# A change to a kernel

A Trainium2 kernel in raw Bass. Each change is traced through the code before it is run; then its result is given, and at the end why.

## The inputs

From the reference program:

~~~python
D_MODEL = 1024
BATCH = 1
SEQ = 256
DEPTH = 2
N_MIXERS = 4
PLE_DIM = 256
ALPHA = (2 * DEPTH) ** 0.25
BETA_INIT = (8 * DEPTH) ** -0.25
LN_EPS = 1e-5
GM_CHUNK = 128
GM_WIDTH = 2 * D_MODEL
GM_GROUPS = 8
FOX_HEADS = 16
FOX_HEAD_DIM = D_MODEL // FOX_HEADS
FOX_BLOCK = 128
GDN_HEADS = 8
GDN_DK = 128
GDN_DV = 128
GDN_CONV = 4
GDN_CHUNK = 64
SSD_INNER = 2 * D_MODEL
SSD_HEAD_DIM = 64
SSD_HEADS = SSD_INNER // SSD_HEAD_DIM
SSD_GROUPS = 4
SSD_STATE = 128
SSD_CONV = 4
SSD_CHUNK = 64
D_FF = 3584
N_EXPERTS = 8
TOP_K = 2
N_LAYERS_PER_MIXER = tuple((DEPTH - m + N_MIXERS - 1) // N_MIXERS for m in range(N_MIXERS))
N_DENSE = (DEPTH + 1) // 2
N_MOE = DEPTH // 2
kernel_name = "hybrid_interleaved_gmlp_fox_gdn_ssd_moe"
~~~

The reference program's inputs, by name, type and shape:

~~~text
x: float32 [1, 256, 1024]
p: float32 [2, 1, 256, 256]
ln_g: float32 [2, 2, 1024]
ln_b: float32 [2, 2, 1024]
gm_w_in: float32 [1, 1024, 4096]
gm_b_in: float32 [1, 4096]
gm_ln_g: float32 [1, 2048]
gm_ln_b: float32 [1, 2048]
gm_w_s: float32 [1, 8, 128, 128]
gm_b_s: float32 [1, 8, 128]
gm_w_out: float32 [1, 2048, 1024]
fox_w_in: float32 [1, 1024, 3088]
fox_b_f: float32 [1, 16]
fox_w_out: float32 [1, 1024, 1024]
gdn_w_in: float32 [0, 1024, 4112]
gdn_conv_w: float32 [0, 4, 3072]
gdn_a_log: float32 [0, 8]
gdn_dt_bias: float32 [0, 8]
gdn_norm_g: float32 [0, 128]
gdn_w_out: float32 [0, 1024, 1024]
ssd_w_in: float32 [0, 1024, 5152]
ssd_conv_w: float32 [0, 4, 3072]
ssd_conv_b: float32 [0, 3072]
ssd_dt_bias: float32 [0, 32]
ssd_a_log: float32 [0, 32]
ssd_d: float32 [0, 32]
ssd_norm_g: float32 [0, 2048]
ssd_w_out: float32 [0, 2048, 1024]
ffn_w_gate: float32 [1, 1024, 3584]
ffn_w_up: float32 [1, 1024, 3584]
ffn_w_down: float32 [1, 3584, 1024]
moe_w_router: float32 [1, 1024, 8]
moe_w_gate: float32 [1, 8, 1024, 3584]
moe_w_up: float32 [1, 8, 1024, 3584]
moe_w_down: float32 [1, 8, 3584, 1024]
ple_w_gate: float32 [2, 1024, 1024]
ple_b_gate: float32 [2, 1024]
ple_w_proj: float32 [2, 256, 1024]
~~~

## The kernel

This version passes the check below. Parts that the changes do not touch are left out, as marked.

~~~python
from contextlib import ExitStack
import concourse.bass as bass
from concourse import mybir
F32 = mybir.dt.float32
F32R = mybir.dt.float32r
BF16 = mybir.dt.bfloat16
I32 = mybir.dt.int32
ALU = mybir.AluOpType
ACT = mybir.ActivationFunctionType
AX = mybir.AxisListType.X
P = 128
W = 512
RAW = 6
SPL = 3
RING = 14
CAP = 96
G3 = 32
LN_EPS = 1e-5
def build_trunk(nc, x, p, ln_g, ln_b, gm_w_in, gm_b_in, gm_ln_g, gm_ln_b, gm_w_s, gm_b_s, gm_w_out,
                fox_w_in, fox_b_f, fox_w_out, ffn_w_gate, ffn_w_up, ffn_w_down,
                moe_w_router, moe_w_gate, moe_w_up, moe_w_down, ple_w_gate, ple_b_gate, ple_w_proj, out):
    _, S, D = x.shape
    DEPTH = p.shape[0]
    PD = p.shape[3]
    T = S // P
    KD = D // P
# ... lines 27 to 29 left out
    H = fox_b_f.shape[1]
# ... lines 31 to 34 left out
    NJ = F // W
# ... lines 36 to 39 left out
    N_GIN = 2 * GW // W
# ... lines 41 to 49 left out
    G_EXP = G_BLK * NJ
# ... lines 51 to 53 left out
    assert G_EXP % RING == 0 and RING == RAW + 2 * SPL + 2 and ROUNDS * CAP >= S and CAP == 3 * G3
# ... lines 55 to 68 left out
    def at(name, shape, dt, offset=None):
# ... lines 70 to 72 left out
        if offset is None:
            offset = cursor[0]
            cursor[0] += (size + 31) // 32 * 32
        return nc.alloc_sbuf_tensor_at(name, shape, dt, offset=offset), offset + (size + 31) // 32 * 32
# ... lines 77 to 81 left out
    split = keep("split", [P, SPL, 2, 4, W], F32R)
    hth_at = cursor[0]
    hth = keep("hth", [P, KD, S], F32R)
    htl = keep("htl", [P, KD, S], F32R)
# ... lines 86 to 205 left out
    ps = [nc.alloc_psum_tensor(f"ps{i}", [P, W], F32) for i in range(8)]
# ... lines 207 to 210 left out
    streams = [dict(hi=sem(f"hi_split{i}"), lo=sem(f"lo_split{i}"), used=sem(f"used{i}"),
# ... lines 212 to 306 left out
    last_gate = sem("last_gate")
# ... lines 308 to 316 left out
    def o_chunk(p, which):
        if p < KD // 2:
            return (oth, otl)[which][:, p, :]
        return (hth, htl)[which][:, p, :]
    def place(g, which):
        return (g, (g + 1) % SPL) if which else (g % RAW, g % SPL)
# ... lines 323 to 333 left out
    def _(sp):
        g = [0]
        def load(src, by_rows=False):
# ... lines 337 to 339 left out
            if n >= RAW:
                sp.wait_ge(streams[0]["lo"], n - RAW + 1)
            dst = flat(raw[:, slot]) if by_rows else raw[:, slot]
            sp.dma_start(dst, src).then_inc(raw_landed[slot], 16)
        for i, nb in enumerate(GIN_ORDER):
            for half in range(2):
                if i == 0:
                    for m in range(T):
                        part = slice(half * W, (half + 1) * W)
# ... lines 349 to 360 left out
        def block_loads(first, g0, gate, up, j, skip=0):
            for n in range(skip, 4):
                wait_load(g0 + n, first + n, cols((gate, up)[n // 2], j * W, n % 2))
        def wait_load(gv, gs, src, by_rows=False):
            slot = gs % RAW
            sp.wait_ge(streams[0]["lo"], gv - RAW + 1)
            dst = flat(raw[:, slot]) if by_rows else raw[:, slot]
            sp.dma_start(dst, src).then_inc(raw_landed[slot], 16)
        def swiglu_loads(first, g0, gate, up, down, headed=False):
            block_loads(first, g0, gate, up, 0, 2 if headed else 0)
            with sp.Fori(1, NJ) as j:
                gj = sp.snap(g0 + 4 + (j - 1) * G_BLK)
# ... lines 373 to 375 left out
            for k in range(2):
                wait_load(g0 + G_EXP - 2 + k, first + G_EXP - 2 + k, rows(down, (NJ - 1) * W + k * 2 * P), True)
# ... lines 378 to 401 left out
        for n in range(N_RING):
            if n < RAW:
                sp.wait_ge(streams[0]["lo"], G_MOE - RAW + 1 + n)
# ... lines 405 to 424 left out
        for nb in range(2):
            for m in range(T):
                pieces = 2 if nb == 1 and m == T - 1 else 1
                for i in range(pieces):
                    sp.wait_ge(streams[1]["h"], 2 * T + 1 + nb * T + m + i)
                    part = slice(nb * W + i * (W // pieces), nb * W + (i + 1) * (W // pieces))
# ... lines 431 to 433 left out
    def _(pool):
# ... lines 435 to 486 left out
        def rest_lo(g, which=0):
            slot, ss = place(g, which)
            st = streams[which]
            if g:
                pool.wait_ge(st["lo"], g)
            pool.wait_ge(st["hi"], g + 1)
            pool.tensor_tensor(split[:, ss, 1], raw[:, slot], split[:, ss, 0].bitcast(F32), ALU.subtract).then_inc(st["lo"], 1)
# ... lines 494 to 520 left out
    def _(act):
        s0 = streams[0]
        def round_hi(g, which=0, times=1):
            slot, ss = place(g, which)
            st = streams[which]
            if which == 0:
                act.wait_ge(raw_landed[slot], 16 * (g // RAW + 1))
            else:
                act.wait_ge(raw_landed2[g], 16)
            if which and g < SPL:
                act.wait_ge(s0["used"], USED_TAIL + G_EXP - RING + RING_SLOT.index(RAW + 2 * ss) + 2)
            if g >= SPL:
                act.wait_ge(st["used"], g - SPL + 1)
            nc.scalar.copy(split[:, ss, 0], raw[:, slot]).then_inc(st["hi"], times)
        def round_at(gv, gs, rv):
            act.wait_ge(raw_landed[gs % RAW], rv * 16)
            act.wait_ge(s0["used"], gv - SPL + 1)
            nc.scalar.copy(split[:, gs % SPL, 0], raw[:, gs % RAW]).then_inc(s0["hi"], 1)
# ... lines 539 to 547 left out
        def ln_sqrt(k, which=0, m=slice(None)):
            act.wait_ge(streams[which]["var"], k)
            nc.scalar.activation(std[:, m], var[:, m], ACT.Sqrt).then_inc(streams[which]["std"], 1)
        def stream_hi(which=0):
            for q in range(2):
                for m in range(T):
                    tp_hi(stream_t(hth, q, m), W, which)
        def norm_sqrt(k, m, which=0):
            ln_sqrt((0 if which else 1 + (k - 1) * T) + m + 1, which, slice(m, m + 1))
        def tile_hi(m, which=0):
            for q in range(2):
                tp_hi(stream_t(hth, q, m), W, which)
        def chunk_hi_of(half, c):
            act.wait_ge(raw_landed[half] if c == 3 else chunk_landed[3 * half + c], 16)
            nc.scalar.copy(split[:, half, 0, c, :], raw[:, half, c, :]).then_inc(s0["hi"] if c == 3 else chunk_hi, 1)
        for m in range(T):
            tp_hi(stream_t(hth, 0, m))
        for c in range(2):
            chunk_hi_of(0, c)
        for m in range(T):
            tp_hi(stream_t(hth, 1, m))
# ... lines 569 to 572 left out
        for i in range(N_GIN):
            round_hi(2 * i + 2)
            round_hi(2 * i + 3)
# ... lines 576 to 581 left out
        for q in range(5):
            if q < 4:
                for m in range(T):
                    tp_hi(stream_t(hth, q % 2, m))
            if q >= 1:
                round_hi(G_GOUT + 2 * q, times=2 if q == 4 else 1)
# ... lines 588 to 591 left out
                if q < 4:
                    round_hi(G_GOUT + 2 * q + 1)
# ... lines 594 to 604 left out
        round_hi(g + 2)
        round_hi(g + 3)
        act.wait_ge(s0["used"], g + 2)
        silu(0)
        round_hi(g + 4)
# ... lines 610 to 631 left out
        assert g_last % SPL == (g + 4) % SPL and g_last % RAW == (g + 4) % RAW
        dense_block(NJ - 1, g_last, (g + 4) // RAW + NJ - 1)
        round_hi(g + G_EXP - 2)
# ... lines 635 to 638 left out
        act.wait_ge(s0["used"], g + G_EXP - SPL)
        for i in range(2):
            nc.scalar.copy(split[:, (g + G_EXP - 1) % SPL, 0, 2 * i:2 * i + 2, :],
# ... lines 642 to 647 left out
        def ple(which, g0, ready, last):
            st = streams[which]
            for nb in range(2):
                for k in range(2):
                    n = g0 + 2 + 2 * nb + k
                    if ready <= n < last:
                        round_hi(n, which)
# ... lines 655 to 660 left out
                if which == 0:
                    for m in range(T):
                        tp_hi(stream_t(hth, nb, m))
        round_hi(G_PLE)
        norm_sqrt(2, 0)
        tile_hi(0)
        round_hi(G_PLE + 1)
        round_hi(G_PLE + 2)
# ... lines 669 to 672 left out
        def small_out(times, bank, n, tok=slice(0, S)):
            act.wait_ge(small_full, times)
            nc.scalar.copy(small_t[0:n, tok], ps[bank][0:n, tok]).then_inc(small_copied, 1)
# ... lines 676 to 691 left out
        def attend(s):
# ... lines 693 to 695 left out
            if 1 <= s <= H:
# ... lines 697 to 700 left out
                for m, (a, b) in enumerate(((0, P), (P, 3 * P))):
                    nc.scalar.activation(prob[:, hd % 3, a:b], ps[2 + hd % 2][:, a:b], ACT.Exp,
                                         bias=nmax[:, hd % 2, m:m + 1], accum_out=rsum[:, hd % 3, m:m + 1])\
# ... lines 704 to 708 left out
        for i in range(3):
            round_hi(G_FIN + 2 * i + 2)
# ... lines 711 to 713 left out
            round_hi(G_FIN + 2 * i + 3)
# ... lines 715 to 720 left out
        round_hi(G_FIN + 8)
        round_hi(G_FIN + 9)
# ... lines 723 to 726 left out
        for i in (4, 5):
            round_hi(G_FIN + 2 * i + 2)
            attend(4 * i - 13)
            attend(4 * i - 12)
            round_hi(G_FIN + 2 * i + 3)
# ... lines 732 to 736 left out
        round_hi(G_FOUT + 2)
# ... lines 738 to 740 left out
        round_hi(G_FOUT + 3)
        attend(H + 3)
        round_hi(G_PROJ)
# ... lines 744 to 747 left out
        small_out(2, 2, NE, slice(0, P))
        tile_hi(1)
        small_out(3, 4, NE, slice(P, S))
# ... lines 751 to 776 left out
            act.dma_start(table[bass.ds(row, CAP), 3 * 2 * P:D].rearrange("(g p) n -> p g n", g=3),
                          y_out[CAP:P, b, :].rearrange("p (g n) -> p g n", g=3)).then_inc(y_stored[b], 16)
        def experts(r, blocks=range(NB)):
            used0, full0, store0, copy0, row0 = [0 if r is None else act.snap(r * n)
                                                 for n in (N_RING, 1, 32 * NE // 2, 2 * NE, NE * CAP)]
            for b in blocks:
                e, j = divmod(b, NJ)
                act.wait_ge(s0["used"], used0 + (G_MOE + gu_at(b) + 4))
                if r is None and b == 1:
                    act.wait_ge(e_hid, 1)
                nc.scalar.activation(m_sg[:, 0:2 * P].rearrange("p (q n) -> p q n", n=P),
                                     ps[hid_bank(r, b, 0)][:, :].rearrange("p (q x) -> p q x", x=2 * P)[:, :, 0:P],
                                     ACT.Silu).then_inc(e_silu, 1)
                nc.scalar.activation(m_sg[:, 2 * P:NQ], ps[hid_bank(r, b, 1)][:, 0:P], ACT.Silu).then_inc(e_silu, 1)
                if j == 0 and e:
                    store(e - 1, used0 + (G_MOE + down_at(b - 1) + 2),
                          None if r is None and e < 3 else store0 + 32 * ((e - 1) // 2),
                          copy0 + 2 * e, row0 + (1 + (e - 1) * CAP))
                if j == 1 and e == NE - 1:
                    act.wait_ge(st_full, full0 + 1)
                    nc.scalar.copy(sel_t[0:CAP, :], ps[4][0:CAP, 0:S]).then_inc(st_copied, 1)
        gathered(0)
        act.wait_ge(gap_ready, 1)
        nc.scalar.activation(gap[:, :], gap[:, :], ACT.Exp).then_inc(gap_exp, 1)
        for m in range(T):
            nc.scalar.mul(acc[:, m, :], h[:, m, :], ALPHA).then_inc(acc_init, 1)
        act.wait_ge(route_ready, 1)
        most = act.value_load(cnt_i[0:1, 0:1], min_val=0, max_val=S)
        experts(None, range(NB - 1))
        with act.If(most > CAP):
            experts(None, [NB - 1])
            with act.Fori(1, ROUNDS) as r:
                store(NE - 1, act.snap(G_MOE + r * N_RING), act.snap(r * (32 * NE // 2) - 32), act.snap(r * (2 * NE)),
                      act.snap(r * (NE * CAP) - (CAP - 1)))
                for m in range(T):
                    nc.scalar.copy(xh[:, m, :], h[:, m, :]).then_inc(xh_ready, 1)
                gathered(r)
                experts(r)
            act.wait_ge(s0["used"], USED_ALL)
            act.wait_ge(rows_added, 2 * T)
            for m in range(T):
# ... lines 818 to 828 stand in the diff
        tile_hi(0, 1)
        norm_sqrt(1, 1, 1)
        tile_hi(1, 1)
        ple(1, 0, 3, 4)
    @block.vector
    def _(dve):
        s0 = streams[0]
        step = [0, 0]
        def seq(ins, which=0):
            s = (dve_step, dve_step2)[which]
            step[which] += 1
            ins.then_inc(s, 1)
            dve.wait_ge(s, step[which])
        def rest_lo(g, which=0, times=1):
            slot, ss = place(g, which)
            st = streams[which]
            dve.wait_ge(st["hi"], g + 1)
            nc.vector.tensor_tensor(split[:, ss, 1], raw[:, slot], split[:, ss, 0].bitcast(F32), ALU.subtract)\
                .then_inc(st["lo"], times)
        def rest_at(gv, gs):
            dve.wait_ge(s0["hi"], gv + 1)
            nc.vector.tensor_tensor(split[:, gs % SPL, 1], raw[:, gs % RAW], split[:, gs % SPL, 0].bitcast(F32),
                                    ALU.subtract).then_inc(s0["lo"], 1)
        nt = [0, 0]
        def tp_lo(dst, hi, n=W, which=0):
            st = streams[which]
            dve.wait_ge(st["tp_hi"], nt[which] + 1)
            bank = ps[6 + nt[which] % 2]
            nc.vector.tensor_tensor(dst, bank[:, 0:n].rearrange("p (c t) -> p c t", t=P), hi.bitcast(F32),
                                    ALU.subtract).then_inc(st["tp_lo"], 1)
            nt[which] += 1
        def stream_t(dst, q, m):
            return dst[:, 4 * q:4 * q + 4, m * P:(m + 1) * P]
        def stream_lo(q, m, which=0):
            tp_lo(stream_t(htl, q, m), stream_t(hth, q, m), W, which)
        def ln_var(n_stats, which=0):
            for m in range(T):
                seq(nc.vector.bn_aggr(mv[:, m, :], stats[:, m, 0:n_stats, :].rearrange("p a b -> p (a b)")), which)
            nc.vector.tensor_scalar(var[:, :], mv[:, :, 1], LN_EPS, None, ALU.add)\
                .then_inc(streams[which]["var"], 1)
        def ln_rstd(k, which=0, m=slice(None)):
# ... lines 870 to 875 left out
        def centre(t, m, part, gain, which=0):
            return nc.vector.scalar_tensor_tensor(out=t[:, m, part], in0=t[:, m, part], scalar=mv[:, m, 0:1],
                                                  in1=gain, op0=ALU.subtract, op1=ALU.mult)
        def scale_bias(dst, t, m, part, bias):
            return nc.vector.scalar_tensor_tensor(out=dst[:, m, part], in0=t[:, m, part],
                                                  scalar=rstd[:, m:m + 1], in1=bias, op0=ALU.mult, op1=ALU.add)
        def acc_stats(m, half, which=0):
            seq(nc.vector.bn_stats(stats[:, m, half, :], acc[:, m, half * W:(half + 1) * W]), which)
        def norm(k, total, par, n, which=0, meanwhile=None):
            for m in range(T):
# ... lines 886 to 904 left out
                for half in range(2):
                    part = slice(half * W, (half + 1) * W)
                    seq(centre(acc, m, part, par[:, 2 * n, part]), which)
                    if half == 0:
                        ln_rstd((0 if which else 1 + (k - 1) * T) + m + 1, which, slice(m, m + 1))
# ... lines 910 to 912 left out
        def residual(k, g_end):
            def total(m, half):
# ... lines 915 to 918 left out
                part = slice(half * W, (half + 1) * W)
# ... lines 920 to 924 left out
        def chunk_lo_of(half, c):
# ... lines 926 to 929 left out
            nc.vector.tensor_tensor(split[:, half, 1, c, :], raw[:, half, c, :], split[:, half, 0, c, :].bitcast(F32),
                                    ALU.subtract).then_inc(s0["lo"] if c == 3 else chunk_lo, 1)
# ... lines 932 to 955 left out
        for i in range(N_GIN):
            rest_lo(2 * i + 2)
            rest_lo(2 * i + 3)
# ... lines 959 to 979 left out
            if i in (4, 5):
                m = i - 4
                for q in range(2):
                    part = slice(q * D, (q + 1) * D)
# ... lines 984 to 986 left out
            for m, q in {5: [(0, 0)], 6: [(0, 1), (1, 0), (1, 1)]}.get(i, []):
                part = slice(q * D, (q + 1) * D)
# ... lines 989 to 994 left out
        for q in range(1, 4):
            if q >= 2:
                rest_lo(G_GOUT + 2 * q - 2)
                rest_lo(G_GOUT + 2 * q - 1)
# ... lines 999 to 1001 left out
        rest_lo(G_GOUT + 6)
        dve.wait_ge(spare_hi, 1)
        nc.vector.tensor_tensor(spare[:, 1], raw[:, (G_FFN + 1) % RAW], spare[:, 0].bitcast(F32), ALU.subtract)
        rest_lo(G_GOUT + 7)
        rest_lo(G_FFN, times=2)
# ... lines 1007 to 1028 left out
        dve.wait_ge(s0["lo"], g + 2)
        rest_lo(g + 2)
        rest_lo(g + 3)
        rest_lo(g + 4)
# ... lines 1033 to 1038 left out
        def turn_rows(q):
            rows = slice(q * G3, (q + 1) * G3)
            blocks = hb[rows, :, :].rearrange("p m (c s n) -> p m c s n", s=4, n=G3)
            for s in range(4):
                to = turned_hb[s * G3:(s + 1) * G3, :, :].rearrange("p c (m t) -> p m c t", m=T)
                last = nc.vector.transpose(to[:, :, :, rows], blocks[:, :, :, s, :])
            return last
        def dense_block(j, gj):
            rest_at(gj + 1, g + 5)
            dve.wait_ge(hid_ready, j * T)
            turn_rows(0)
            turn_rows(1)
            rest_at(gj + 2, g + 6)
            turn_rows(2)
            turn_rows(3).then_inc(hb_turned, 1)
            rest_at(gj + 3, g + 7)
            dve.wait_ge(hb_hi, j)
            nc.vector.tensor_tensor(btl[:, :, :], turned_hb[:, :, :], bth[:, :, :].bitcast(F32), ALU.subtract)\
                .then_inc(hb_lo, 1)
            rest_at(gj + 4, g + 8)
            rest_at(gj + 5, g + 9)
            dve.wait_ge(silu_done, j * T + T)
            dve.wait_ge(s0["used"], gj + 4)
            dve.wait_ge(hb_turned, j)
            hid(j)
            rest_at(gj + 6, g + 10)
        with dve.Fori(1, NJ - 1) as j:
            gj = dve.snap(g + 4 + (j - 1) * G_BLK)
            dense_block(j, gj)
            parts((j - 1) * (2 * T - 1), gj + 4)
        g_last = g + 4 + (NJ - 2) * G_BLK
        assert g_last % SPL == (g + 4) % SPL and g_last % RAW == (g + 4) % RAW
        dense_block(NJ - 1, g_last)
        for i in range(2 * T):
            part_in(i, (NJ - 2) * (2 * T - 1), g_last + 4, 4 + i % 2)
            if i == 1:
                for m in range(T):
                    tp_lo(btl2[:, :, m * P:(m + 1) * P], bth2[:, :, m * P:(m + 1) * P])
        ss = (g + G_EXP - 1) % SPL
        for i in range(2):
            dve.wait_ge(s0["hi"] if i else down_hi, g + G_EXP if i else 1)
            nc.vector.tensor_tensor(split[:, ss, 1, 2 * i:2 * i + 2, :],
                                    raw[:, (g + G_EXP - 1) % RAW, 2 * i:2 * i + 2, :],
                                    split[:, ss, 0, 2 * i:2 * i + 2, :].bitcast(F32), ALU.subtract)\
                .then_inc(s0["lo"] if i else down_lo, 1)
# ... lines 1084 to 1095 stand in the diff
                    part = slice(nb * W + i * n, nb * W + (i + 1) * n)
                    nc.vector.tensor_tensor(sig[:, m, part], ps[2 * (1 - nb) + m][:, i * n:(i + 1) * n],
                                            ple_b[:, which, part], ALU.add).then_inc(st["gb"], 1)
                def gated(m, i=0, pieces=1):
                    n = W // pieces
                    part = slice(nb * W + i * n, nb * W + (i + 1) * n)
                    dve.wait_ge(st["gs"], nb * T + m + i + 1)
                    seq(nc.vector.tensor_tensor(sig[:, m, part], sig[:, m, part], pp[:, m, part], ALU.mult), which)
                    nc.vector.tensor_tensor(h[:, m, part], h[:, m, part], sig[:, m, part], ALU.add)\
                        .then_inc(st["h"], 1)
                if nb == 1 and which == 1:
                    dve.wait_ge(last_gate, 1)
                    bias(0)
                    gated(0)
                    dve.wait_ge(st["used"], g0 + 4)
                    for i in range(2):
                        bias(1, i, 2)
                    for i in range(2):
                        gated(1, i, 2)
                else:
                    dve.wait_ge(st["used"], g0 + 2 + 2 * nb)
                    for m in range(T):
                        bias(m)
                    for m in range(T):
                        gated(m)
                if which == 0:
                    for m in range(T):
                        stream_lo(nb, m)
        def gate_rest(i):
            rest_lo(G_PLE + 1 + i)
        norm(2, last_part, ln0, 1, meanwhile=gate_rest)
        dve.wait_ge(pleb_landed, 16)
        ple(0, G_PLE + 1, pp0, G_PLE + 7)
        dve.wait_ge(small_split, 1)
        nc.vector.tensor_tensor(wfl[:, :, :], wf[:, :, :], wfh[:, :, :].bitcast(F32), ALU.subtract)\
            .then_inc(small_split, 1)
        dve.wait_ge(small_split, 3)
        nc.vector.tensor_tensor(wrl[:, :, :], wr[:, :, :], wrh[:, :, :].bitcast(F32), ALU.subtract)\
            .then_inc(small_split, 1)
        def attend(s):
            if 0 <= s - 2 < H:
                hd = s - 2
                dve.wait_ge(at_exp, T * (hd + 1))
                seq(nc.vector.reciprocal(rinv[:, hd % 3, :], rsum[:, hd % 3, :]))
                for m, (a, b) in enumerate(((0, P), (P, 3 * P))):
                    part = prob[:, hd % 3, a:b]
                    ins = nc.vector.tensor_scalar(part, part, rinv[:, hd % 3, m:m + 1], None, ALU.mult)
                ins.then_inc(at_norm, 1)
            if s >= 6 and s % 2 == 0:
                p = (s - 6) // 2
                dve.wait_ge(at_ohi, p + 1)
                nc.vector.tensor_tensor(o_chunk(p, 1), ps[5][:, 0:S], o_chunk(p, 0).bitcast(F32), ALU.subtract)\
                    .then_inc(at_olo, 1)
            if 0 <= s - 1 < H:
                hd = s - 1
                dve.wait_ge(at_log, hd + 1)
                for m, (a, b) in enumerate(((0, P), (P, 3 * P))):
                    nc.vector.tensor_reduce(nmax[:, hd % 2, m:m + 1], ps[2 + hd % 2][:, a:b], AX, ALU.max,
                                            negate=True).then_inc(at_max, 1)
            if 0 <= s - 3 < H:
                hd = s - 3
                dve.wait_ge(at_pt, hd + 1)
# ... lines 1158 to 1160 left out
        for i in range(3):
            rest_lo(G_FIN + 2 * i + 2)
# ... lines 1163 to 1166 left out
            rest_lo(G_FIN + 2 * i + 3)
# ... lines 1168 to 1185 left out
        rest_lo(G_FIN + 8)
        rest_lo(G_FIN + 9)
        attend(1)
        attend(2)
        for i in (4, 5):
            rest_lo(G_FIN + 2 * i + 2)
            attend(4 * i - 13)
            attend(4 * i - 12)
            rest_lo(G_FIN + 2 * i + 3)
# ... lines 1195 to 1198 left out
        rest_lo(G_FOUT + 2)
# ... lines 1200 to 1202 left out
        rest_lo(G_FOUT + 3)
        attend(H + 4)
        rest_lo(G_PROJ)
# ... lines 1206 to 1242 left out
        def first_experts(half):
            return slice(4 * half, 4 * half + 4)
# ... lines 1245 to 1295 left out
        def experts(r, blocks=range(NB)):
# ... lines 1297 to 1309 left out
                for q in range(4):
                    blocks = m_hb[q * G3:(q + 1) * G3, :].rearrange("p (c s n) -> p c s n", s=4, n=G3)
                    for s in range(4):
                        last = nc.vector.transpose(m_bt[s * G3:(s + 1) * G3, b % 2, q, :, :], blocks[:, :, s, :])
                last.then_inc(bt_ready, 1)
            for b in blocks:
                e, j = divmod(b, NJ)
                hidden(b)
                turn_hidden(b)
                if j == 0 and e == NE - 1:
                    if r is not None:
                        dve.wait_ge(st_full, full0)
                    select(slice(e, e + 1) if r is None else bass.ds(dve.snap(r * NE + e), 1))
                if r is None and e == NE - 1 and NJ - 1 - 2 * T <= j < NJ - 1:
                    add_rows(j - (NJ - 1 - 2 * T), 0)
        gathered(0)
        route_weights()
        rows_to_gather()
        dve.wait_ge(acc_init, 2 * T)
        weights(NE - 1)
        dve.wait_ge(route_ready, 1)
        most = dve.value_load(cnt_i[0:1, 0:1], min_val=0, max_val=S)
        experts(None, range(NB - 1))
        with dve.If(most > CAP):
            experts(None, [NB - 1])
            with dve.Fori(1, ROUNDS) as r:
                rest_x(dve.snap(r * T))
                select_every(lambda half: bass.ds(dve.snap(r * NE + 4 * half), 4))
                gathered(r)
                experts(r)
            for e in range(NE):
                seq(nc.vector.tensor_scalar(row_of[:, :, e], slots[:, :, e], float(e * CAP), None, ALU.add))
            for r in range(1, ROUNDS):
                seq(nc.vector.tensor_scalar(row_pick[:, :, :], slots[:, :, 0:NE], float(r * CAP + 1),
                                            float((NE - 1) * CAP), ALU.is_ge, ALU.mult))
                seq(nc.vector.tensor_tensor(row_of[:, :, :], row_of[:, :, :], row_pick[:, :, :], ALU.add))
            last_one = row_of[:, :, NE - 1]
            seq(nc.vector.tensor_scalar(row_f[:, 0, :], slots[:, :, NE - 1], float((ROUNDS - 1) * CAP + 1), None, ALU.is_ge))
            seq(nc.vector.tensor_tensor(row_f[:, 1, :], last_one, row_f[:, 0, :], ALU.mult))
            seq(nc.vector.tensor_tensor(last_one, last_one, row_f[:, 1, :], ALU.subtract))
            rows_of_tokens(1 + TABLE - CAP)
# ... lines 1351 to 1360 stand in the diff
        def last_total(m, half):
            dve.wait_ge(last_full, 2 * m + half + 1)
            seq(add_weighted(m, half, LAST_BANKS[2 * m + half]), 1)
        norm(1, last_total, par_b, 1, 1)
        ple(1, 0, pp1, 4)
    @block.tensor
    def _(pe):
        s0 = streams[0]
        def mm(o, a, b, start, stop):
            return nc.tensor.matmul(o, a, b, start=start, stop=stop)
        def mm3(o, ah, al, slot, c, start, stop):
            w = spare if slot is None else split[:, slot]
            mm(o, ah, w[:, 0, c], start, False)
            mm(o, ah, w[:, 1, c], False, False)
            return mm(o, al, w[:, 0, c], False, stop)
        nt = [0, 0]
        def turn(srcs, which=0):
            st = streams[which]
            n = nt[which]
            if n >= 2:
                pe.wait_ge(st["tp_lo"], n - 1)
            for c, src in enumerate(srcs):
                last = nc.tensor.transpose(ps[6 + n % 2][:, c * P:(c + 1) * P], src, ident[:, :])
            last.then_inc(st["tp"], 1)
            nt[which] += 1
        def turned(which=0):
            pe.wait_ge(streams[which]["tp_lo"], nt[which])
        def quarter(t, m, q):
            return [t[:, m, (4 * q + c) * P:(4 * q + c + 1) * P] for c in range(4)]
        def cols_granules(g, banks, st=s0, g_of=None, fresh=None, between=None):
            for half in range(2):
                if fresh is not None:
                    pe.wait_ge(st["tp_lo"], fresh + T * (half + 1))
                pe.wait_ge(st["lo"], g + half + 1)
                for c in range(4):
                    k = 4 * half + c
                    for m in range(T):
                        tok = slice(m * P, (m + 1) * P)
                        last = mm3(ps[banks[m]][:, :], hth[:, k, tok], htl[:, k, tok],
                                   ((g if g_of is None else g_of) + half) % SPL, c, k == 0, k == KD - 1)
                last.then_inc(st["used"], 1)
                if half == 0 and between is not None:
                    between()
        def cols_by_tile(g, banks, fresh, st=s0, offset=0, between=None):
            for m in range(T):
                tok = slice(m * P, (m + 1) * P)
                for half in range(2):
                    pe.wait_ge(st["tp_lo"], fresh + 2 * m + half + 1)
                    if m == 0:
                        pe.wait_ge(st["lo"], g + half + 1)
                    for c in range(4):
                        k = 4 * half + c
                        last = mm3(ps[banks[m]][:, :], hth[:, k, tok], htl[:, k, tok],
                                   None if g + half == G_FFN + 1 else (g + offset + half) % SPL, c,
                                   k == 0, k == KD - 1)
                    if m == T - 1:
                        last.then_inc(st["used"], 1)
                    if m == 0 and half == 1 and between is not None:
                        between()
        def rows_granule(g, ah, al, k0, first, final, banks=(0, 1, 2, 3)):
            pe.wait_ge(s0["lo"], g + 1)
            for kk in range(2):
                for m in range(T):
                    tok = slice(m * P, (m + 1) * P)
                    for half in range(2):
                        last = mm3(ps[banks[2 * m + half]][:, :], ah[:, k0 + kk, tok], al[:, k0 + kk, tok], g % SPL,
                                   2 * kk + half, first and kk == 0, final and kk == 1)
            last.then_inc(s0["used"], 1)
        def rows_last(g, ah, al, k0):
            pe.wait_ge(s0["lo"], g + 2)
            for m in range(T):
                tok = slice(m * P, (m + 1) * P)
                for half in range(2):
                    for kk in range(4):
                        last = mm3(ps[2 * m + half][:, :], ah[:, k0 + kk, tok], al[:, k0 + kk, tok],
                                   (g + kk // 2) % SPL, 2 * (kk % 2) + half, False, kk == 3)
# ... lines 1437 to 1443 left out
        def cols_by_chunk():
            for half in range(2):
                pe.wait_ge(s0["tp_lo"], T * (half + 1))
                for c in range(4):
                    if c == 3:
                        pe.wait_ge(s0["lo"], half + 1)
# ... lines 1450 to 1452 left out
                    for m in range(T):
                        last = mm3(ps[m][:, :], hth[:, k, m * P:(m + 1) * P], htl[:, k, m * P:(m + 1) * P], half, c,
# ... lines 1455 to 1458 left out
        def keep_busy(bank, n, wide=False):
            a, b = (ident, ident) if wide else (ident_b, ones_b)
            for _ in range(n):
                mm(ps[bank][:, 0:P], a[:, :], b[:, :], True, True)
# ... lines 1463 to 1466 left out
        def spatial(q):
            for m in range(T):
                if q >= 1:
                    pe.wait_ge(mixed, ((q - 1) * T + m + 1) * 2)
                for k in range(2):
                    grp = 2 * q + k
                    last = mm(ps[4 + m][:, k * GC:(k + 1) * GC], ws_t[:, grp, :], v[:, m, grp * GC:(grp + 1) * GC],
# ... lines 1474 to 1479 left out
        for i in range(N_GIN):
# ... lines 1481 to 1484 left out
            else:
                cols_granules(2 * i, [i % 2 * 2, i % 2 * 2 + 1],
                              between=first_spatial if i == N_GIN - 1 else None)
# ... lines 1488 to 1498 left out
        def u_product(q):
            pe.wait_ge(s0["tp_lo"], n_u + T * (q + 1))
            if q == 3:
                rows_last(G_GOUT + 6, hth, htl, 4)
                return
            for k in range(2):
                rows_granule(G_GOUT + 2 * q + k, hth, htl, 4 * (q % 2) + 2 * k, q == 0 and k == 0, False)
# ... lines 1506 to 1519 left out
        def turn_half(q, which=0):
# ... lines 1521 to 1524 left out
        def turn_tile(m, which=0, between=None):
            for q in range(2):
                n_h[0] += 1
                if q and between is not None:
                    between()
                pe.wait_ge(streams[which]["h"], n_h[0])
                turn(quarter(h, m, q), which)
        fresh = nt[0]
        turn_tile(0)
        g = G_FFN
        def down(gv, gs, n0, between=None):
            pe.wait_ge(s0["lo"], gv + 2)
            for i in range(2 * T):
                m, half = i // 2, i % 2
                if i == 2 and between is not None:
                    between()
                if i >= 2:
                    pe.wait_ge(part_added, n0 + (i - 1))
                for kk in range(4):
                    tok = slice(m * P, (m + 1) * P)
                    last = mm3(ps[4 + i % 2][:, :], bth[:, kk, tok], btl[:, kk, tok], (gs + kk // 2) % SPL,
                               2 * (kk % 2) + half, kk == 0, kk == 3)
                if i < 2 * T - 1:
                    last.then_inc(part_full, 1)
                else:
                    last.then_inc(s0["used"], 2)
        pe.wait_ge(const_ready, 1)
        keep_busy(4, 20)
        cols_by_tile(g, [0, 1], fresh, between=lambda: turn_tile(1))
        cols_granules(g + 2, [2, 3])
        pe.wait_ge(pn_landed[0], 16)
        turn_embedding(pn0)
        def dense_block(j, gj, between=None):
            pe.wait_ge(silu_done, j * T)
            cols_granules(gj, [0, 1], g_of=g + 4)
            pe.wait_ge(hid_ready, j * T)
            cols_granules(gj + 2, [2, 3], g_of=g + 6)
            pe.wait_ge(hb_lo, j)
            down(gj + 4, g + 8, (j - 1) * (2 * T), between)
        def turn_last():
            pe.wait_ge(hid_ready, NJ * T)
            for m in range(T):
                turn([hb[:, m, c * P:(c + 1) * P] for c in range(4)])
        with pe.Fori(1, NJ - 1) as j:
            dense_block(j, pe.snap(g + 4 + (j - 1) * G_BLK))
        dense_block(NJ - 1, g + 4 + (NJ - 2) * G_BLK, turn_last)
        for m in range(T):
            pe.wait_ge(s0["tp_lo"], nt[0] - T + m + 1)
            tok = slice(m * P, (m + 1) * P)
            for i in range(2):
                gd = g + G_EXP - 2 + i
                if i == 0:
                    pe.wait_ge(s0["lo"], gd + 1)
                for kk in range(2):
                    if i:
                        pe.wait_ge(s0["lo"] if kk else down_lo, gd + 1 if kk else 1)
                    for half in range(2):
                        last = mm3(ps[2 * m + half][:, :], bth2[:, 2 * i + kk, tok], btl2[:, 2 * i + kk, tok],
                                   gd % SPL, 2 * kk + half, i == 0 and kk == 0, i == 1 and kk == 1)
                        if i and kk and (m < T - 1 or half == 0):
                            last.then_inc(part_full, 1)
        last.then_inc(s0["used"], 2)
# ... lines 1587 to 1607 stand in the diff
        rows_granule(G_PLE, pth, ptl, 0, True, True, banks=(4, 5, 0, 1))
        pe.wait_ge(part_added, (NJ - 1) * 2 * T + 3)
        ple(0, G_PLE + 1, fresh, lambda: turn_tile(1))
        n_fin = nt[0] - T
        def small(bank, n, wsh, wsl, fresh, tiles=range(T)):
            for m in tiles:
                tok = slice(m * P, (m + 1) * P)
                o = ps[bank][0:n, tok]
                for k in range(KD):
                    if fresh is not None and k % 4 == 0:
                        pe.wait_ge(s0["tp_lo"], fresh + 2 * m + k // 4 + 1)
                    mm(o, wsh[:, k, :], hth[:, k, tok], k == 0, False)
                    mm(o, wsl[:, k, :], hth[:, k, tok], False, False)
                    last = mm(o, wsh[:, k, :], htl[:, k, tok], False, k == KD - 1)
            last.then_inc(small_full, 1)
        def small_turn(bank, n, times, tiles=range(T)):
            pe.wait_ge(small_copied, times)
            for m in tiles:
                last = nc.tensor.transpose(ps[bank][:, m * n:(m + 1) * n], small_t[0:n, m * P:(m + 1) * P],
                                           ident[0:n, 0:n])
            return last
        def prefix(bank, n, src, upto, every):
            mm(ps[bank][:, 0:n], upto[:, :], src[:, 0, :], True, True)
            mm(ps[bank][:, n:2 * n], upto[:, :], src[:, 1, :], True, False)
            return mm(ps[bank][:, n:2 * n], every[:, :], src[:, 0, :], False, True)
        def attend(s):
            if s < H:
                if s == 0:
                    pe.wait_ge(fin_copied, T * 2)
                    pe.wait_ge(qk_ready, 4 * T)
                if s == H // 2:
                    pe.wait_ge(fin_copied, T * 5)
                if s >= 2:
                    pe.wait_ge(at_qkc, s - 1)
                for i, t in enumerate((q_nat, k_nat)):
                    for m in range(T):
                        last = nc.tensor.transpose(ps[6 + s % 2][0:FA, i * S + m * P:i * S + (m + 1) * P],
                                                   t[:, m, s, :], ident[:, :])
                last.then_inc(at_qk, 1)
            if 0 <= s - 1 < H:
                hd = s - 1
# ... lines 1649 to 1655 left out
                mm(bank[:, 0:P], qk_t[0:FA, b, 0:P], qk_t[0:FA, b, S:S + P], True, False)
                mm(bank[:, 0:P], ident_b[:, :], mask[:, :], False, True)
                mm(bank[:, P:3 * P], qk_t[0:FA, b, P:2 * P], qk_t[0:FA, b, S:2 * S], True, False)
                mm(bank[:, 2 * P:3 * P], ident_b[:, :], mask[:, :], False, True).then_inc(at_log, 1)
            if s >= 5 and s % 2:
# ... lines 1661 to 1666 left out
                for m in range(T):
                    for b in range(2):
                        hd = 2 * p + b
                        last = mm(ps[5][b * DH:(b + 1) * DH, m * P:S], v_nat[:, m, hd * DH:(hd + 1) * DH],
# ... lines 1671 to 1684 left out
        def fin_first():
            def product(k, m):
                tok = slice(m * P, (m + 1) * P)
                return mm3(ps[2 + m][:, :], hth[:, k, tok], htl[:, k, tok], (G_FIN + k // 4) % SPL, k % 4,
# ... lines 1689 to 1694 left out
            pe.wait_ge(s0["lo"], G_FIN + 1)
# ... lines 1696 to 1701 left out
            pe.wait_ge(s0["lo"], G_FIN + 2)
# ... lines 1703 to 1707 left out
        def fin_block(i):
            for half in range(2):
                pe.wait_ge(s0["lo"], G_FIN + 2 * i + half + 1)
                for c in range(4):
                    k = 4 * half + c
                    for m in range(T):
                        tok = slice(m * P, (m + 1) * P)
                        last = mm3(ps[m][:, :], hth[:, k, tok], htl[:, k, tok], (G_FIN + 2 * i + half) % SPL, c,
# ... lines 1716 to 1720 left out
        def out_granule(g, m):
            tok = slice(m * P, (m + 1) * P)
            for kk in range(2):
                k = 2 * (g - G_FOUT) + kk
                for half in range(2):
                    last = mm3(ps[2 * m + half][:, :], oth[:, k, tok], otl[:, k, tok], g % SPL, 2 * kk + half,
# ... lines 1727 to 1729 left out
        for i in range(N_FIN):
# ... lines 1731 to 1736 left out
            elif i < 3:
                cols_granules(G_FIN + 2 * i, [(i + 1) % 2 * 2, (i + 1) % 2 * 2 + 1],
                              between=(lambda: small_turn(4, H, 1).then_inc(f_full, 1)) if i == 1 else None)
# ... lines 1740 to 1751 left out
        pe.wait_ge(s0["lo"], G_FOUT + 2)
# ... lines 1753 to 1764 left out
        rows_last(G_FOUT + 2, hth, htl, 4)
        fresh = nt[0]
# ... lines 1767 to 1770 left out
        small(2, NE, wrh, wrl, fresh, (0,))
# ... lines 1772 to 1774 left out
        small(4, NE, wrh, wrl, fresh, (1,))
# ... lines 1776 to 1779 left out
        mm(ps[2][:, T * NE:(T + 1) * NE], ones_b[:, :], member_b[:, 0, :], True, False)
        mm(ps[2][:, T * NE:(T + 1) * NE], ones_b[:, :], member_b[:, 1, :], False, True).then_inc(rank_full, 1)
        def gather(done, at_e, x_at):
            def products(half, k, x, first):
                n = half * KD + k
                for m in range(T):
                    one = every[:, m, 4 * half:4 * half + 4, :].rearrange("p e s -> p (e s)")
                    last = mm(ps[GX_BANK[n]][:, 0:NQ], x[:, m, k * P:(k + 1) * P], one, first and m == 0,
# ... lines 1788 to 1791 left out
            for half in range(2):
                pe.wait_ge(every_ready, at_e + half)
                ahead = 6 * (1 - half)
                for k in range(ahead):
# ... lines 1796 to 1800 left out
                for k in range(KD):
                    n = half * KD + k
                    if k >= ahead:
# ... lines 1804 to 1807 left out
        def scatter_last(bank, m, half):
            return mm(ps[bank][:, :], sel_t[0:CAP, m * P:(m + 1) * P], y_last[0:CAP, half * W:(half + 1) * W],
                      True, True)
        def experts(r):
# ... lines 1812 to 1816 left out
            def gate_up(b):
                for half in range(2):
                    slot = landed(gu_at(b) + 2 * half)
                    assert landed(gu_at(b) + 2 * half + 1) == slot + 1
                    for c in range(4):
                        k = 4 * half + c
                        for t, q, n in PIECES:
                            grp, n0 = (t, q) if t < 3 else (q, 3)
                            tok = b // NJ % 4 * CAP + grp * G3
                            o = ps[hid_bank(r, b, q // 2)][t * G3:(t + 1) * G3, q % 2 * 2 * P:(q % 2 + n) * 2 * P]
                            both = ring[:, slot:slot + 2, c, n0 * P:(n0 + n) * P]
                            last = mm(o.rearrange("p (q x n) -> p q x n", q=n, x=2), xt[:, b // NJ // 4, k, tok:tok + G3],
# ... lines 1829 to 1831 left out
            def down(b):
                pe.wait_ge(bt_ready, hid0 + (b + 1))
                parts = (PIECES,) if b < NB - 1 else (PIECES[:5], PIECES[5:])
                for x, pieces in enumerate(parts):
                    for i in range(2):
                        slot = landed(down_at(b) + i)
                        for kk in range(2):
                            c = 2 * i + kk
                            for t, q, n in pieces:
                                grp, n0 = (t, q) if t < 3 else (q, 3)
                                tok = m_bt[:, b % 2, grp, c, :] if c < 3 else m_bt[:, b % 2, 3, grp, :]
                                last = mm(ps[2 + q // 2][t * G3:(t + 1) * G3, q % 2 * 2 * P:(q % 2 + n) * 2 * P], tok,
# ... lines 1844 to 1918 left out
~~~

## The check

Each version is built for the chip and then run in the instruction-level simulator with its race detector on. The run must end, and the outputs must be finite and agree with the reference within bounds. A version can fail by a data race, a semaphore race, a deadlock, NaN or inf, wrong values, a read of memory that it has not written, or a refusal by the build. The simulator fills memory that was never written with NaN and refuses most reads of bytes that still belong to an earlier tile.

## Change 1, to the kernel above

~~~diff
--- before.py
+++ after.py
@@ -818,11 +818,13 @@
                 nc.scalar.mul(acc[:, m, :], h[:, m, :], ALPHA).then_inc(acc_init, 1)
             for b in range(2):
                 act.wait_ge(y_stored[b], 32 * (4 * ROUNDS - b))
+            round_hi(0, 1)
         with act.If(most <= CAP):
+            round_hi(0, 1)
             experts(None, [NB - 1])
         for b in range(2):
             act.wait_ge(y_stored[b], 32 * (4 - b))
-        for n in range(SPL):
+        for n in range(1, SPL):
             round_hi(n, 1)
         unfold_last()
         norm_sqrt(1, 0, 1)
@@ -1084,12 +1086,10 @@
         rest_lo(G_PLE)
         def ple(which, g0, pp, last):
             st = streams[which]
-            if which == 1:
-                dve.wait_ge(st["lo"], 2)
             for nb in range(2):
                 for i in range(2):
                     n = g0 + 2 + 2 * nb + i
-                    if n < last:
+                    if n < last and (which == 0 or n > 2):
                         rest_lo(n, which)
                 def bias(m, i=0, pieces=1):
                     n = W // pieces
@@ -1351,10 +1351,12 @@
             dve.wait_ge(acc_init, 3 * T)
             for i in range(2 * T):
                 add_rows(i, 1)
+            rest_lo(0, 1)
         with dve.If(most <= CAP):
+            rest_lo(0, 1)
             experts(None, [NB - 1])
-        rest_lo(0, 1)
         rest_lo(1, 1)
+        rest_lo(2, 1)
         dve.wait_ge(rows_added, 2 * T)
         dve.wait_ge(s0["used"], USED_TAIL + G_EXP)
         nc.vector.tensor_copy(y_last[0:CAP, W:W + 2 * P], ps[3][0:CAP, 0:2 * P]).then_inc(last_bank3, 1)
@@ -1587,21 +1589,28 @@
         def ple(which, g0, fresh, between=None):
             st = streams[which]
             offset = which
-            cols_by_tile(g0, [2, 3], fresh, st, offset, between)
+            def second(m, half):
+                tok = slice(m * P, (m + 1) * P)
+                ss = (offset + g0 + 2 + half) % SPL
+                pe.wait_ge(st["lo"], g0 + 3 + half)
+                for c in range(4):
+                    k = 4 * half + c
+                    mm(ps[m][:, :], hth[:, k, tok], split[:, ss, 0, c, :], k == 0, False)
+                    mm(ps[m][:, :], hth[:, k, tok], split[:, ss, 1, c, :], False, False)
+                    last = mm(ps[m][:, :], htl[:, k, tok], split[:, ss, 0, c, :], False,
+                              k == KD - 1)
+                return last
+            def ahead():
+                second(0, 0)
+                between()
+            cols_by_tile(g0, [2, 3], fresh, st, offset, between if which == 0 else ahead)
             if which == 0:
                 pe.wait_ge(proj_copied, 2 * T)
                 cols_granules(g0 + 2, [0, 1], between=lambda: turn_half(0))
                 return
-            for m in range(T):
-                tok = slice(m * P, (m + 1) * P)
-                for k in range(KD):
-                    if m == 0 and k % 4 == 0:
-                        pe.wait_ge(st["lo"], g0 + 3 + k // 4)
-                    last = mm3(ps[m][:, :], hth[:, k, tok], htl[:, k, tok], (offset + g0 + 2 + k // 4) % SPL,
-                               k % 4, k == 0, k == KD - 1)
-                if m == 0:
-                    last.then_inc(last_gate, 1)
-            last.then_inc(st["used"], 2)
+            second(1, 0)
+            second(0, 1).then_inc(last_gate, 1)
+            second(1, 1).then_inc(st["used"], 2)
         fresh = nt[0]
         turn_tile(0)
         pe.wait_ge(part_added, (NJ - 1) * 2 * T + 2)
~~~

### Trace

1. The hunks in order.
 - ACT: `round_hi(0, 1)` goes into both `If` bodies. In `most <= CAP` it stands before `experts(None, [NB - 1])`, and the later loop becomes granules 1 and 2. It touches `raw[:, 0]`, split slot 1 and stream 1's `hi`.
 - DVE `ple`: the wait on its own `lo` at 2 goes, and for `which == 1` only granule 3 is rounded there.
 - DVE: `rest_lo(0, 1)` enters both bodies, and `rest_lo(2, 1)` follows `rest_lo(1, 1)` before `norm`.
 - PE `ple(1, ...)`: the product into banks 0 and 1 is cut into four `second` calls, the first issued inside `cols_by_tile`.

2. Slots. `place(g, 1)` gives `(g, (g + 1) % SPL)`, so granules 0, 1, 2, 3 use raw slots 0, 1, 2, 3 and split slots 1, 2, 0, 1. In `second`, `ss = (1 + 0 + 2 + half) % 3` is 0 for half 0 and 1 for half 1, matching granules 2 and 3. The operands `split[:, ss, 0, c, :]` and `split[:, ss, 1, c, :]` are what `mm3` took.

3. ACT counts. `hi` is raised once in exactly one body, the conditions being complementary. The loop then gives 2 and 3, and `ple(1, 0, 3, 4)` gives 4. Each granule is rounded once.

4. DVE counts. `lo` goes to 1 in the body, 2 and 3 after it, and 4 in `ple`: `n` takes 2, 3, 4, 5, and the test admits only 3. The removed `dve.wait_ge(st["lo"], 2)` waited on increments that DVE itself made for granules 0 and 1. Granule 3's subtraction reads `raw[:, 3]` and `split[:, 1, 0]`, neither written by DVE. It overwrites `split[:, 1, 1]`, which DVE wrote for granule 0. That is ordered by a round trip: DVE lo 0, PE's lo wait, PE `used` 1, ACT `round_hi(3)`, DVE's hi wait at 4. The removal closes.

5. Can ACT's early `round_hi(0, 1)` deadlock? It waits for `raw_landed2[0]` at 16 and for `used >= USED_TAIL + G_EXP - 14 + RING_SLOT.index(8) + 2`. The final count on this path appears to be `USED_TAIL + G_EXP`, for which DVE waits after the body. ACT's silu for block NB-1 waits for `gu_at(b) + 4`, and the store wait uses `down_at(b - 1) + 2`. If `down(NB - 2)` does not need the last silu, only the last two down granules, positions 12 and 13, depend on it. The early wait is then reachable when `index(8) + 2 <= 12`. The assert in `gate_up` keeps its granules in adjacent slots, which fits pair 8, 9 sitting in a gate/up position. The table `RING_SLOT`, the order `gu_at` and SP's load of raw slot 0 are left out; nothing printed makes the wait unreachable.

6. DVE's early `rest_lo(0, 1)` waits for hi at 1 before `hidden(NB - 1)`. ACT's blocks up to NB-2 need only DVE work issued earlier, so the two engines meet without a cycle, given step 5. The wait's `+ 2` covers both ring slots 8 and 9 if they are neighbours in the table, so the hi and lo halves are free together.

7. The `most > CAP` body. ACT has waited for `USED_ALL`, which covers every ring read, before its `round_hi(0, 1)`. DVE's `rest_lo(0, 1)` follows through `hi`. No store wait depends on it. This closes.

8. DVE's `rest_lo(2, 1)` now comes before the wait for `USED_TAIL + G_EXP` and before `last_bank3`. It needs hi at 3, made by ACT's loop ahead of `unfold_last()`, so ACT does not need `last_bank3` first. It writes `split[:, 0, 1]`, ring slot 7, after ACT's wait for the pair 6, 7. This closes on the same pairing as step 6.

9. PE trip through `cols_by_tile(0, [2, 3], ...)`. m = 0: `tp_lo` at fresh+1 and lo at 1, then fresh+2 and lo at 2, into bank 2. Then `ahead` runs `second(0, 0)`: lo at 3, slot 0, k = 0..3 of tile 0 into bank 0, with `start` true only at k = 0. Does lo 3 depend on `turn_tile(1)`? No, because step 8 puts it before `norm`. Then `between()` runs; the call passing it is left out, but `tile_hi(1, 1)` on ACT needs that turn. m = 1 follows into bank 3, raising `used` to 1 and 2.

10. Granule 3: ACT's `round_hi(3, 1)` needs used at 1, raised when both tiles have read granule 0's slot 1. `second(1, 0)` needs only lo 3, and `second(0, 1)` waits for lo 4. DVE makes lo 4 at the start of `ple`, before its used wait at 2. There is no cycle.

11. Accumulation. Bank 0 gets k = 0..3, then transposes in banks 6 and 7 and products in banks 3 and 1, then k = 4..7 without start. By the Trainium skill's PSUM page a start clears bits only in its own bank and quadrants, so bank 0's partial sum survives. Stop falls at k = 7.

12. Readers. `second(0, 1).then_inc(last_gate, 1)` completes bank 0, and `bias(0)` reads it after that wait. `second(1, 1)` raises used from 2 to 4, the value awaited before `bias(1, ...)` reads bank 1. The skill's TensorE page states that MATMULs complete in program order, so the increments cover the earlier calls.

13. Is bank 0 free at `second(0, 0)`? It is now written before tile 1 is turned, while `last_total(1, half)` reads `LAST_BANKS[2 + half]`. If bank 0 belonged to tile 1, DVE might still be reading it. If it belongs to tile 0 or to neither, `tp_lo` at fresh+2 follows the read, since tile 0's sums feed its transposes. `LAST_BANKS` and part of `norm` are left out. Bank 2 is written equally early, which fits a list chosen with tile 0's early product in mind. No printed line shows a conflict.

14. Counts, slots and accumulation all close. The riskiest new access is the early write of bank 0, guarded by `tp_lo` at fresh+2 if that bank is not tile 1's. The second risk is the ring wait moved before the last block. The forecast is that the version passes, with a bank race as the main alternative.

Verdict before the run: it passes the check (chance of passing: 69 in 100).

### Result

The version passed the check.

## Why change 1 passed

A near version failed with a data race:

~~~text
PsumBankConflict: PSUM bank conflict (core 0): DVE READ(ps1) and the earlier PE WRITE(ps1) both use PSUM bank 1, partitions 0-31, and nothing orders them: the earlier instruction is PE instruction #8981 and engine DVE is only synchronized with PE instructions through #8969.
Prior Instruction I-17146 :  PE Matmult out=[dt.float32@ps1_set+256:[[512, 128], [1, 256]]] in=[dt.float32r@split_52_set+5888:[[12288, 128], [1, 256]], dt.float32r@htl_54_set+1920:[[2048, 128], [1, 128]]] start_tensor_calc=False stop_tensor_calc=True tile_size=(128, 128) tile_position=(0, 0)  update:S[used1]+=2
[cut]
~~~

From that version to this one:

~~~diff
--- before.py
+++ after.py
@@ -1108,10 +1108,9 @@
                     bias(0)
                     gated(0)
-                    dve.wait_ge(last_gate, 2)
-                    bias(1, 0, 2)
-                    gated(1, 0, 2)
                     dve.wait_ge(st["used"], g0 + 4)
-                    bias(1, 1, 2)
-                    gated(1, 1, 2)
+                    for i in range(2):
+                        bias(1, i, 2)
+                    for i in range(2):
+                        gated(1, i, 2)
                 else:
                     dve.wait_ge(st["used"], g0 + 2 + 2 * nb)
@@ -1591,5 +1590,5 @@
             st = streams[which]
             offset = which
-            def second(m, half, columns=slice(0, W)):
+            def second(m, half):
                 tok = slice(m * P, (m + 1) * P)
                 ss = (offset + g0 + 2 + half) % SPL
@@ -1597,8 +1596,8 @@
                 for c in range(4):
                     k = 4 * half + c
-                    mm(ps[m][:, columns], hth[:, k, tok], split[:, ss, 0, c, columns], k == 0, False)
-                    mm(ps[m][:, columns], hth[:, k, tok], split[:, ss, 1, c, columns], False, False)
-                    last = mm(ps[m][:, columns], htl[:, k, tok], split[:, ss, 0, c, columns], False,
-                              k == KD - 1 and columns.stop == W)
+                    mm(ps[m][:, :], hth[:, k, tok], split[:, ss, 0, c, :], k == 0, False)
+                    mm(ps[m][:, :], hth[:, k, tok], split[:, ss, 1, c, :], False, False)
+                    last = mm(ps[m][:, :], htl[:, k, tok], split[:, ss, 0, c, :], False,
+                              k == KD - 1)
                 return last
             def ahead():
@@ -1612,6 +1611,5 @@
             second(1, 0)
             second(0, 1).then_inc(last_gate, 1)
-            second(1, 1, slice(0, W // 2)).then_inc(last_gate, 1)
-            second(1, 1, slice(W // 2, W)).then_inc(st["used"], 2)
+            second(1, 1).then_inc(st["used"], 2)
         fresh = nt[0]
         turn_tile(0)
~~~

The easiest place to break is the handover of bank 1 from PE to DVE. All the products of tile 1's second half must be finished before `bias(1, i, 2)` reads any column of the bank. `second(1, 1).then_inc(st["used"], 2)` and `dve.wait_ge(st["used"], g0 + 4)` keep that order. `cols_by_tile` raises `used` to 2 and this call raises it to 4, with g0 = 0.

The near version issued `second(1, 1, slice(0, W // 2))` with a `last_gate` increment, and DVE read after `dve.wait_ge(last_gate, 2)`. Nothing ordered that read after the writes of the right half. The message's write is at `ps1_set+256`, with stop true and `S[used1]+=2`, so it is the last matmul of the right half. The split offset 5888 is 4096 + 3 × 512 + 256, and the htl offset 1920 is 7 × 256 + 128: slot 1, k = 7, tile 1. DVE was synchronized through #8969, twelve instructions earlier, exactly four chunks of three matmuls. The read is likely `bias(1, 0, 2)`.

The deciding rule comes from the message and the Trainium skill's PSUM page: two engines conflict per bank and quadrant, even at disjoint columns. Bank 0 is handed over whole, by `last_gate` after `second(0, 1)`.

On a chip. No chip run of this version is shown, and a pass in the simulator leaves that open.

The trace in hindsight. The forecast was right. Step 12 decided it: `used` goes from 2 to 4 with the whole of `second(1, 1)`, and DVE waits for 4 before reading bank 1. Step 5 rested on the left-out `RING_SLOT`, `gu_at` and SP loads, steps 6 and 8 on the same neighbour pairing, and step 13 on the left-out `LAST_BANKS` and part of `norm`. The pass settles these for the simulator only on the path of `most` that ran: the ring wait there is reachable, and the early write of bank 0 is ordered after its last reader. If `most > CAP` ran, the early wait before the last block in the other body was not tried. The run does not tell which printed or hidden line orders that write, nor show which path of `most` was taken.

To carry over. When a PSUM product is split or reordered so that another engine may start reading sooner, check that the reader's wait covers the last write anywhere in that bank and quadrant, not only in the columns it reads.
